# A change to a kernel

A Trainium2 kernel in Tile for eight cores. Each change is traced through the code before it is run; then its result is given, and at the end why.

## The inputs

From the reference program:

~~~python
D_MODEL = 1024
BATCH = 1
SEQ = 512
DEPTH = 2
GRID_W = 64
CTX_LEN = 256
N_MIXERS = 2
N_ATTN_LAYERS = (DEPTH + 1) // 2
N_SSM_LAYERS = DEPTH // 2
HEAD_DIM = 128
N_HEADS = D_MODEL // HEAD_DIM
N_KV_HEADS = 2
KV_REP = N_HEADS // N_KV_HEADS
Q_BLOCK = 128
ROPE_THETA = 10000.0
SSM_GROUP = 16
SSM_GROUPS = D_MODEL // SSM_GROUP
SSM_STATE = 64
STEP_MIN = 1e-3
STEP_MAX = 1e-1
D_FF = 2816
CONV_W = 3
N_MOD = 6
EPS = 1e-6
kernel_name = "hybrid_attn_s5_convffn_dit"
~~~

The reference program's inputs, by name, type and shape, before any split over the cores:

~~~text
x: bfloat16 [1, 512, 1024]
c: bfloat16 [1, 1024]
ctx: bfloat16 [1, 256, 1024]
c_ctx: bfloat16 [1024]
w_mod: bfloat16 [2, 1024, 6144]
b_mod: bfloat16 [2, 6144]
g_pre_mix: bfloat16 [2, 1024]
g_post_mix: bfloat16 [2, 1024]
g_pre_ffn: bfloat16 [2, 1024]
g_post_ffn: bfloat16 [2, 1024]
w_qkv: bfloat16 [1, 1024, 1536]
q_norm_g: bfloat16 [1, 128]
k_norm_g: bfloat16 [1, 128]
w_o: bfloat16 [1, 1024, 1024]
ssm_lambda_re: bfloat16 [1, 2, 64, 64]
ssm_lambda_im: bfloat16 [1, 2, 64, 64]
ssm_log_step: bfloat16 [1, 2, 64]
ssm_b_re: bfloat16 [1, 2, 64, 64, 16]
ssm_b_im: bfloat16 [1, 2, 64, 64, 16]
ssm_c_re: bfloat16 [1, 2, 64, 16, 64]
ssm_c_im: bfloat16 [1, 2, 64, 16, 64]
ssm_d: bfloat16 [1, 1024]
w_glu_a: bfloat16 [1, 1024, 1024]
w_glu_b: bfloat16 [1, 1024, 1024]
w_up: bfloat16 [2, 1024, 5632]
conv_w: bfloat16 [2, 3, 5632]
conv_b: bfloat16 [2, 5632]
w_down: bfloat16 [2, 2816, 1024]
~~~

## The kernel

This version passes the check below. Parts that the changes do not touch are left out, as marked.

~~~python
import math
import numpy as np
import concourse.bass as bass
from concourse import mybir
F32 = mybir.dt.float32
F16 = mybir.dt.float16
BF = mybir.dt.bfloat16
I32 = mybir.dt.int32
ACT = mybir.ActivationFunctionType
ALU = mybir.AluOpType
AX = mybir.AxisListType
GROUPS = [list(range(8))]
CORES = ("core_a", "core_b", "hbm")
EPS = 1e-6
KT = 8
NCTX, NLAT = 32, 64
FW = (128, 128, 96)
CTX, LAT = 0, 1
NS = (NCTX, NLAT)
def input_shard_spec():
    return {
        "c": (None, CORES),
        "c_ctx": (CORES,),
        "w_mod": (None, CORES, None),
# ... lines 25 to 56 left out
class K:
    def __init__(self, tc, ins, out):
        self.tc, self.nc, self.ins, self.out = tc, tc.nc, ins, out
# ... lines 60 to 62 left out
        self.pl, self.uid_mm = None, 0
        self.L = None
        self.parts = ((0, 3), (3, 6), (6, 8))
    def sync(self, inst, other):
        self.tc.add_manual_dep(
            inst.ins, other.ins.name,
            mybir.DependencyInfo(mybir.DependencyClass.Sync, mybir.DependencyReason.DATA), reason="gate")
    def table(self, name):
        self.nc.scalar.preload_act_table_set(name)
    def act(self, out, in_, func, **kw):
        return self.nc.scalar.activation(out, in_, func, **kw)
    def t(self, shape, dt, name, tag=None, pool=None, **kw):
        self.uid += 1
        pool = pool or self.sb
        return pool.tile(shape, dt, name=f"{name}_{self.uid}", tag=tag or f"{name}_{self.uid}", **kw)
# ... lines 78 to 83 left out
    def ps(self):
        self.uid += 1
        if self.pl is not None and self.uid_mm % 7 >= 3:
            p = self.pl.tile([128, 512], F32, name=f"mx_{self.uid}", tag="mx", bufs=4)
        else:
            p = self.pp.tile([128, 512], F32, name=f"mm_{self.uid}", tag="mm", bufs=3)
        self.uid_mm += 1
        return p
# ... lines 92 to 94 left out
    def psx(self):
        self.uid += 1
        return self.pp.tile([128, 512], F32, name=f"pre_{self.uid}", tag="pre", bufs=1)
    def psk(self):
        return self.ps()
    def coll(self, out, in_, kind, pat):
        with self.tc.collective(replica_groups=GROUPS, shared_outs=[out], sems=1) as cc:
            (r,) = cc.sems
            i = cc.remote_dma_broadcast_einops(out, in_, remote_sem=r, **{kind: pat})
            cc.wait_inc(r, i, acquire=[out])
    def block(self, outs):
        return self.tc.collective(replica_groups=GROUPS, shared_outs=outs, sems=len(outs))
    def send(self, cc, i, out, in_, kind):
        pat = {"repeat": "R p f -> S p R f", "rearrange": "R p S f -> S p R f"}[kind]
        n = cc.remote_dma_broadcast_einops(out, in_, remote_sem=cc.sems[i], **{kind: pat})
        cc.wait_inc(cc.sems[i], n, acquire=[out])
    def warm(self, n):
        p = self.psx()
        for _ in range(n):
            self.nc.tensor.matmul(p[:], lhsT=self.ones[:], rhs=self.wtile[:], start=True, stop=True)
    def allgather(self, out, in_):
        self.coll(out, in_, "repeat", "R p f -> S p R f")
    def alltoall(self, out, in_):
        self.coll(out, in_, "rearrange", "R p S f -> S p R f")
# ... lines 119 to 122 left out
    def run(self):
        tc, nc = self.tc, self.nc
        E = mybir.EngineType
        with tc.sbuf_pool(name="sb", bufs=1) as self.sb, tc.sbuf_pool(name="rot", bufs=2) as self.rot_pool, \
                tc.psum_pool(name="pp", bufs=1) as self.pp, \
                tc.manual_schedule(engines={E.PE, E.DVE, E.Activation, E.SP, E.Pool}):
          with tc.sbuf_pool(name="early", bufs=1) as self.E, tc.psum_pool(name="pe", bufs=1) as self.pe:
            self.setup()
            self.entry()
            self.qkv()
            V, P = nc.vector, nc.gpsimd
# ... lines 134 to 143 stand in the diff
            self.weights_sum(1)
            next(self.bc)
            self.wo(LAT, 1)
            bl = self.boundary(LAT, self.pwo[LAT], self.PM[0, 0], self.G[0, 1], self.S[0, 1], 0, cc, 2)
# ... lines 148 to 155 stand in the diff
            self.load_down(0, gate)
            self.conv_cols()
            upc = self.ffn_up(0, CTX)
            next(upc)
            next(bl)
            self.drain(bl)
            block.__exit__(None, None, None)
            self.mod_copy()
            self.mod_gather()
            self.weights_sum(2)
            self.pool_products(2)
            self.table("silu_and_others")
          with tc.sbuf_pool(name="late", bufs=1, reuse_waits="tile") as self.L, \
                  tc.psum_pool(name="pl", bufs=1, reuse_waits="tile") as self.pl:
            self.U = self.t([64, 8, 2, 16, 8], F16, "U", pool=self.L)
            P.memset(self.U[:].rearrange("p a b c d -> p (a b c d)"), 0.0)
            self.drain(upc)
            up = self.ffn_up(0, LAT)
            next(up)
            self.drain(self.ffn_down(0, CTX))
            self.mod_finish()
# ... lines 177 to 203 stand in the diff
            self.kernel(5, 0)
            next(el)
            self.table("gelu_apprx_tanh_and_others")
            self.kernel(6, 0)
            self.drain(el)
            self.kernel(7, 0)
            self.toeplitz()
            for b in range(2, 4):
                for r in range(2):
                    self.turn_weights(b, r)
            self.ssm()
            self.table("abs_reciprocal_sqrt_and_small")
            self.glu_end()
            self.table("silu_and_others")
            self.warm(10)
            self.drain(self.ffn_up(1, LAT))
            self.table("abs_reciprocal_sqrt_and_small")
            self.drain(self.ffn_down(1, LAT))
            self.warm(5)
            self.drain(self.ffn_end(1, LAT))
    def drain(self, g):
        for _ in g:
            pass
    def load(self, out, in_, gate=None, eng=None):
        d = (eng or self.nc.sync).dma_start(out=out, in_=in_)
        if gate is not None:
            self.sync(d, gate)
# ... lines 231 to 236 stand in the diff
        self.H = H = (slice(0, 64), slice(64, 128))
        aq, gq = nc.scalar, nc.gpsimd
        self.ones = t([128, 128], BF, "ones")
        nc.vector.memset(self.ones[:], 1.0)
        self.wtile = t([128, 512], BF, "wtile")
        nc.vector.memset(self.wtile[:], 0.0)
        self.eps = t([128, 3], F32, "eps")
        for i, v in enumerate((EPS, 4 * EPS, math.pi / 2)):
            nc.vector.memset(self.eps[:, i:i + 1], v)
        self.vr3 = t([16, 352], BF, "vr3", pool=self.E)
# ... lines 247 to 255 stand in the diff
        for d in range(2):
            for i, nm in enumerate(("ssm_lambda_im", "ssm_lambda_re")):
                self.load(self.lam[H[d], 1 - i, :], ins[nm][0][d].rearrange("g n -> n g"), eng=gq)
        for d in range(2):
            self.load(self.lst[H[d], :], ins["ssm_log_step"][0][d:d + 1, :].to_broadcast([64, 8]), eng=aq)
        self.c16 = t([128, 352], F16, "c16")
        self.load(self.c16[:], k16[:, 0:352])
        xo = t([96, 1024], BF, "xo", pool=self.E)
        self.xo = [xo[64:96, :], xo[0:64, :]]
        for s, nm in ((LAT, "x"), (CTX, "ctx")):
            self.load(self.xo[s], ins[nm][0][bass.ds(pid * NS[s], NS[s]), :])
        self.load(self.c32[:], k32[:])
        vr1 = t([112, 128], BF, "vr1", pool=self.E)
        self.load(vr1[0:96, :], ins["b_mod"].rearrange("l (m p) -> (l m) p", p=128))
        self.load(vr1[96:112, :], ins["g_pre_mix"].rearrange("l (k p) -> (l k) p", p=128))
        vr2 = t([51, 128], BF, "vr2", pool=self.E)
        self.ident, self.rotm, self.perm = (self.c16[:, a:b] for a, b in ((0, 128), (128, 256), (256, 352)))
        self.rope = t([128, 1024], F16, "rope", pool=self.E)
        self.cos, self.sin = self.rope[:, 0:512], self.rope[:, 512:1024]
# ... lines 275 to 285 left out
    def columns_late(self):
        nc = self.nc
        p = self.psx()
# ... lines 289 to 293 left out
        self.gd = self.gT[:, 66:67]
    def g(self, kind, l):
        o = 16 * kind + 8 * l
        return self.gT[:, o:o + 8]
    def load_qk(self, gate):
        ins, t, pid = self.ins, self.t, self.pid
        self.wqkv = t([128, KT, 3, 128], BF, "wqkv", pool=self.E)
        wq = ins["w_qkv"][0].rearrange("(k p) n -> p k n", p=128)
        kv = (pid // 4) * 128
        for i, o in ((1, kv + 1024), (0, pid * 128)):
            self.load(self.wqkv[:, :, i, :], wq[:, :, bass.ds(o, 128)], gate)
# ... lines 305 to 311 stand in the diff
        for j, nm in enumerate(("q_norm_g", "k_norm_g", "ssm_d")):
            self.load(vr2[48 + j:49 + j, :], ins[nm][:, :], gate)
        for h in range(2):
# ... lines 315 to 320 stand in the diff
                self.load(self.raw[self.H[d], i], self.ins[("ssm_b_re", "ssm_b_im")[i]][0][d].rearrange("g n c -> n g c"), eng=self.nc.gpsimd)
    def bulk(self, gate):
        nc, ins, t, pid, H = self.nc, self.ins, self.t, self.pid, self.H
        self.load(self.rope[:], self.k16[:, 352:], gate)
        self.load(self.wmb[:], ins["w_mod"][0][:, 2048:6144], gate)
        self.wo_w = t([128, 8, 1024], BF, "wo", tag="w16")
        src = ins["w_o"][0].rearrange("(k p) n -> p k n", p=128)
        for h in range(2):
            self.load(self.wo_w[:, 4 * h:4 * h + 4], src[:, 4 * h:4 * h + 4], gate)
        self.wu, self.wd = [], []
        self.load_up(0, gate)
        self.load_mod(gate, 0)
    def load_mod(self, gate, part):
        ins, t = self.ins, self.t
        if part == 0:
            self.wm1 = []
        for tag, a, b in ((("wma", 0, 2048), ("ut1", 5120, 6144)), (("wd", 2048, 5120),))[part]:
            tile = t([128, b - a], BF, "wmt", tag=tag)
            self.load(tile[:], ins["w_mod"][1][:, a:b], gate)
            self.wm1.append((tile, a, b))
    def load_ffn(self, l, gate):
        self.load_up(l, gate)
        self.load_down(l, gate)
    def load_up(self, l, gate):
        ins, t, pid = self.ins, self.t, self.pid
        wu = t([128, KT, 2, 352], BF, "wu", tag="wu")
        src = ins["w_up"][l].rearrange("(k p) n -> p k n", p=128)
        for h in (1, 0):
            self.load(wu[:, :, h, :], src[:, :, bass.ds(pid * 352 + 2816 * h, 352)], gate)
        self.wu.append(wu)
    def load_down(self, l, gate):
        ins, t = self.ins, self.t
        wd = t([128, 3, 1024], BF, "wd", tag="wd")
        self.load(wd[:, 0:2, :], ins["w_down"][l][0:256, :].rearrange("(k p) n -> p k n", p=128), gate)
        self.load(wd[0:96, 2, :], ins["w_down"][l][256:352, :], gate)
        self.wd.append(wd)
    def conv_cols(self):
        nc = self.nc
        self.cv = self.t([128, 48], F32, "cv")
        p = self.ps()
        for ft in range(3):
            w = FW[ft]
            nc.tensor.matmul(p[0:w, 16 * ft:16 * ft + 16], lhsT=self.vr3[:, 128 * ft:128 * ft + w], rhs=self.ident[0:16, 0:16], start=True, stop=True)
        nc.vector.tensor_copy(self.cv[:, 0:32], p[:, 0:32])
        nc.vector.tensor_copy(self.cv[0:96, 32:48], p[0:96, 32:48])
    def entry(self):
        nc, t, H = self.nc, self.t, self.H
        V = nc.vector
        self.raw = t([128, 2, 8, 16], BF, "raw")
        self.crow = t([128, 2, 2, 64], BF, "crow")
# ... lines 371 to 377 stand in the diff
        dt = t([128, 8], F32, "dt", pool=self.E)
        W = t([128, 3, 8], F32, "ssw", pool=self.E)
        self.warm(8)
        self.mod_gemv(0, 0, 2, [(self.wma, 0, 2048)])
        g = self.mod_send()
        self.load_qk(g)
        self.act(dt[:], self.lst[:], ACT.Exp)
        V.tensor_mul(W[:, 0], self.lam[:, 0], dt[:])
        V.scalar_tensor_tensor(W[:, 1], self.lam[:, 1], 1.0 / (2 * math.pi), dt[:], ALU.mult, ALU.mult)
        self.reduce_turns(W[:, 1], W[:, 1], 8)
        self.reduce_turns(W[:, 2], W[:, 1], 8, 16.0)
        rbs, xr, px = [], [], []
        for s in range(2):
            n = NS[s]
            p = self.ps()
            o = (64, 0)[s]
            for k in range(KT):
                nc.tensor.matmul(p[:, k * n:(k + 1) * n], lhsT=self.xo[s][:, 128 * k:128 * k + 128], rhs=self.ident[o:o + n, o:o + n], start=True, stop=True)
            px.append(p)
        sqs = [self.rt([128, KT * n], BF, "bsq%d" % n) for n in NS]
        for s in range(2):
            self.act(sqs[s][:], px[s][:, 0:KT * NS[s]], ACT.Square)
        for s in range(2):
            rbs.append(self.stat(sqs[s], NS[s]))
# ... lines 402 to 405 left out
        mag = self.mag = t([128, 8, 34], F32, "mag")
        ang = self.ang = t([128, 2, 8, 82], F32, "ang")
        f0, f1 = (ang[:, i].rearrange("p b c -> p (b c)") for i in range(2))
        nc.gpsimd.tensor_tensor(mag[:], b(0, 34), c(0, 34), ALU.mult)
        self.load_raw()
        V.tensor_tensor(ang[:, 0, :, 0:34], b(1, 34), c(0, 34), ALU.mult)
        V.tensor_tensor(ang[:, 0, :, 34:82], b(2, 48), c(34, 48), ALU.mult)
        self.S_rot, self.C_rot = ang[:, 0, :, 34:82], ang[:, 1, :, 34:82]
        k = self.t([128, 656], F32, "pk", pool=self.E)[:]
        for s in range(2):
            n = NS[s]
# ... lines 417 to 425 stand in the diff
        self.table("silu_and_others")
        for s in range(2):
            self.act(self.x[s][:], px[s][:, 0:KT * NS[s]], ACT.Identity)
        self.mod_finish()
        G, S = self.G[0, 0], self.S[0, 0]
        self.ev = [self.ev_tiles(s) for s in range(2)]
        with self.block([a[:] for e in self.ev for a in e]) as cc:
            for s in range(2):
                n = NS[s]
                v3 = lambda a: a.rearrange("p (k n) -> p k n", n=n)
                bk = lambda a: a[:, s, :].unsqueeze(2).to_broadcast([128, KT, n])
                h = t([128, KT, n], F16, "h", tag="h%d" % s, bufs=2)
# ... lines 438 to 452 stand in the diff
        pv = p[:, 0:(m1 - m0) * 16].rearrange("p (c s) -> p c s", s=2)
        for c in range((m1 - m0) * 8):
            o = (m0 * 8 + c) * 128
            w, a = next((w, a) for w, a, b in wm if a <= o < b)
            nc.tensor.matmul(pv[:, c, :], lhsT=w[:, o - a:o - a + 128], rhs=self.silu[:], start=True, stop=True)
        self.pend = (l, m0, m1, pv)
    def mod_copy(self):
        l, m0, m1, pv = self.pend
        mine = self.t([128, 2, (m1 - m0) * 8], F32, "modp")
        cp = self.nc.vector.tensor_copy(mine[:], pv.rearrange("p c s -> p s c"))
        self.pend = (l, m0, m1, mine)
# ... lines 464 to 494 left out
    def pre_vec(self, l, i):
        nc = self.nc
        g = self.G[l, i] = self.t([128, 2, 8], F32, "G")
        for s in range(2):
            nc.vector.scalar_tensor_tensor(g[:, s], self.modT[:, l, s, 3 * i + 1, :], 1.0, self.g(2 * i, l), ALU.add, ALU.mult)
        self.S[l, i] = self.modT[:, l, :, 3 * i, :]
# ... lines 501 to 508 left out
    def qkv(self):
        nc, t = self.nc, self.t
        self.qT, self.kT = [None, None], [None, None]
        self.v = t([128, 6, 128], BF, "v", pool=self.E)
        def proj(s, which, p, ks=range(KT)):
            n = NS[s]
            for k in ks:
                i = nc.tensor.matmul(p[:, 0:8 * n].rearrange("p (r n) -> p r n", n=n), lhsT=self.wqkv[:, k, which, :], rhs=self.evk(s, k), start=(k == 0), stop=(k == KT - 1))
            return i
        vt = t([128, 768], BF, "vt", pool=self.E)
        def values(s):
            p = self.ps()
            proj(s, 2, p)
            o, w = (0, 256) if s == CTX else (256, 512)
            self.act(vt[:, o:o + w], p[:, 0:w], ACT.Identity)
        def turn_values(a, b, e):
            p = self.ps()
# ... lines 526 to 528 left out
        def square(p):
            sq = self.rt([128, 512], BF, "sq", self.E)
            self.act(sq[:], p, ACT.Square)
            return sq
        def stat(sq):
            p2 = self.ps()
            nc.tensor.matmul(p2[:], lhsT=self.ones[:], rhs=sq[:], start=True, stop=True)
            rb = self.e2([128, 512], F32)
            self.rsqrt(rb[:], p2[:], 1.0 / 128)
            return rb
        def norm(p, which, rb, N):
            qn = t([128, N], F16, "qn", pool=self.E)
            nc.vector.scalar_tensor_tensor(qn[:], p, self.gq[:, which:which + 1], rb, ALU.mult, ALU.mult)
            return qn
        def rope(qn):
            p3 = self.ps()
            nc.tensor.matmul(p3[:], lhsT=self.rotm, rhs=qn[:], start=True, stop=True)
            a = self.rt([128, 512], F16, "ra", self.E)
            b = self.rt([128, 512], F16, "rbb", self.E)
            nc.vector.tensor_mul(a[:], qn[:], self.cos)
            nc.vector.tensor_mul(b[:], p3[:], self.sin)
            q = t([128, 512], F16, "qr", pool=self.E)
            nc.vector.tensor_add(q[:], a[:], b[:])
            return q
        def diag(m):
            nc.vector.reciprocal(m[:, 2:3], m[:, 1:2])
            dg = self.rt([128, 128], F16, "dgp", self.E)
            nc.vector.tensor_scalar(dg[:], self.ident, m[:, 2:3], None, ALU.mult)
            return dg
        def soften(pr, m, p):
            self.act(pr, p, ACT.Exp, bias=m[:, 0:1], accum_out=m[:, 1:2])
        send = [t([128, 8, n], BF, "os", pool=self.E) for n in NS]
        self.orecv = [t([128, 8, n], BF, "or") for n in NS]
        every = self.mod_slots(0, 2, 6)
# ... lines 563 to 568 stand in the diff
        next(bx)
        pc = self.ps()
        self.bulk(proj(CTX, 1, pc[:, 0:256]))
        proj(CTX, 0, pc[:, 256:512])
        sc = square(pc[:, 0:512])
        pl = [self.ps2(), self.ps2()]
        proj(LAT, 1, pl[0][:, 0:512], range(0, 4))
        self.columns_late()
        rc = stat(sc)
        proj(LAT, 1, pl[0][:, 0:512], range(4, 8))
        sk = square(pl[0][:, 0:512])
        proj(LAT, 0, pl[1][:, 0:512], range(0, 4))
        rk = stat(sk)
        proj(LAT, 0, pl[1][:, 0:512], range(4, 8))
        self.kT[CTX] = norm(pc[:, 0:256], 1, rc[:, 0:256], 256)
        self.qT[CTX] = norm(pc[:, 256:512], 0, rc[:, 256:512], 256)
# ... lines 585 to 593 stand in the diff
        psc = self.psx()
        mc = [self.rt([128, 3], F32, "mxc", self.E) for _ in range(2)]
        cs = [slice(256 * i, 256 * i + 256) for i in range(2)]
        prc = t([128, 512], F16, "prc", pool=self.E)
        for i in range(2):
            nc.tensor.matmul(psc[:, cs[i]], lhsT=self.qT[CTX][:, 128 * i:128 * i + 128], rhs=self.kT[CTX][:], start=True, stop=True)
        qn = norm(pl[1][:, 0:512], 0, rq[:], 512)
        pv = self.ps()
        proj(LAT, 2, pv, range(0, 2))
        self.qT[LAT] = rope(qn)
        proj(LAT, 2, pv, range(2, 6))
# ... lines 605 to 610 left out
        def scores(i):
            q = self.qT[LAT][:, 128 * i:128 * i + 128]
            p = sp[i] = self.ps2()
            nc.tensor.matmul(p[:, 256:512], lhsT=q, rhs=self.kT[CTX][:], start=True, stop=True)
            nc.tensor.matmul(p[:, 512:1024], lhsT=q, rhs=self.kT[LAT][:], start=True, stop=True)
# ... lines 616 to 618 left out
        def turn(i, dg):
            pts[i] = [self.ps(), self.ps()]
            for j in range(6):
                nc.tensor.matmul(pts[i][j // 3][:, 128 * (j % 3):128 * (j % 3) + 128], lhsT=prs[i][:, 128 * j:128 * j + 128], rhs=dg[:], start=True, stop=True)
        def turn_ctx():
            p = self.ps()
# ... lines 625 to 627 left out
        def mix_ctx(pt):
            pTc = t([128, 4, 128], F16, "pTc", pool=self.E)
            self.act(pTc[:].rearrange("p a b -> p (a b)"), pt[:], ACT.Identity)
            p = self.psx()
# ... lines 632 to 635 left out
        def leave_ctx(p):
            self.act(send[CTX][:].rearrange("p a b -> p (a b)"), p[:, 0:256], ACT.Identity)
            self.send(cc, 1, self.orecv[CTX][:], send[CTX][:], "rearrange")
        def copy_out(i, j):
            if i not in pTs:
                pTs[i] = self.rt([128, 6, 128], F16, "pT", self.E)
            self.evac(j, pTs[i][:, 3 * j:3 * j + 3, :].rearrange("p a b -> p (a b)"), pts[i][j][:, 0:384])
        def mix(i):
            p = po[i] = self.psx()
            for kt in range(6):
                nc.tensor.matmul(p[:, 0:128], lhsT=self.v[:, kt, :], rhs=pTs[i][:, kt, :], start=(kt == 0), stop=(kt == 5))
        def leave(i):
            return self.act(send[LAT][:, 2 * i:2 * i + 2, :].rearrange("p a b -> p (a b)"), po[i][:, 0:128], ACT.Identity)
        pTs, po = {}, {}
        def tile(i):
            pr = prs[i] = self.rt([128, 768], F16, "pr", self.E)
# ... lines 652 to 656 left out
        proj(LAT, 2, pv, range(6, 8))
        tile(0)
        self.act(vt[:, 256:768], pv[:], ACT.Identity)
        self.mod_gemv(0, 2, 6, [(self.wmb, 2048, 6144)])
# ... lines 661 to 664 left out
        self.send(cc, 0, every[:], self.mine(), "repeat")
# ... lines 666 to 670 left out
        for i in range(1, 6):
# ... lines 672 to 696 left out
            if i == 3:
                self.drain(bx)
                self.pwo = [[], []]
                self.wo(CTX, 0)
        self.send(cc, 2, self.orecv[LAT][:], send[LAT][:], "rearrange")
        block.__exit__(None, None, None)
        self.wo(CTX, 1)
        self.table("abs_reciprocal_sqrt_and_small")
        self.mod_finish()
    def wo(self, s, half):
        nc = self.nc
        n = NS[s]
        p = self.ps()
        for i in range(4):
            m = 4 * half + i
# ... lines 712 to 720 stand in the diff
        self.rsqrt(rb[:], p[:, 0:n], 1.0 / 1024, eps)
        return rb
    def post(self, s, zs, PM, eps):
        nc = self.nc
        n = NS[s]
        v3 = lambda a: a.rearrange("p (k n) -> p k n", n=n)
# ... lines 727 to 742 stand in the diff
        yield 1
    def boundary(self, s, zs, PM, G, S, eps, cc=None, first=0):
        nc, t = self.nc, self.t
        n = NS[s]
        v3 = lambda a: a.rearrange("p (k n) -> p k n", n=n)
        parts = [slice(0, 4), slice(4, 8)] if s == LAT else [slice(0, 8)]
        bk = lambda a, ks: a[:, s, ks].unsqueeze(2).to_broadcast([128, ks.stop - ks.start, n])
        bt = lambda a, ks: a.unsqueeze(1).to_broadcast([128, ks.stop - ks.start, n])
        yield from self.post(s, zs, PM, eps)
        zm, rb = self.zm, self.rb
        xn = t([128, KT * n], F32, "xn", tag="x%d" % s, bufs=2)
        sq2 = self.rt([128, KT * n], BF, "bsq%d" % n)
        for ks in parts:
            c = slice(ks.start * n, ks.stop * n)
            nc.vector.tensor_tensor(v3(zm[:, c]), v3(zm[:, c]), bt(rb[:], ks), ALU.mult)
# ... lines 758 to 760 left out
        yield 1
        xg = self.rt([128, KT * n], BF, "zm%d" % n)
        nc.vector.tensor_tensor(v3(xg[:]), v3(xn[:]), bk(G, slice(0, 8)), ALU.mult)
        rb2 = self.stat(sq2, n)
        yield 1
        self.h = h = t([128, KT, n], F16, "h", tag="h%d" % s, bufs=2)
        for i, ks in enumerate([slice(0, 4), slice(4, 8)] if cc else [slice(0, 8)]):
            x3 = v3(xg[:])[:, ks]
            nc.vector.tensor_tensor(x3, x3, bt(rb2[:], ks), ALU.mult)
            self.hgate = nc.vector.tensor_tensor(h[:, ks], x3, bk(S, ks), ALU.add)
            if cc:
                self.send_h(cc, first + i, s, i, h)
    def ev_tiles(self, s):
        return [self.t([128, 8, 4 * NS[s]], F16, "ev", tag="ev%d%d" % (s, i)) for i in range(2)]
    def evk(self, s, k):
        return self.ev[s][k // 4][:].rearrange("p r (k n) -> p r k n", n=NS[s])[:, :, k % 4, :]
    def send_h(self, cc, i, s, half, h):
        self.send(cc, i, self.ev[s][half][:], h[:, 4 * half:4 * half + 4, :].rearrange("p k n -> p (k n)"), "repeat")
    def ffn_up(self, l, s):
        nc, t = self.nc, self.t
        n = NS[s]
# ... lines 782 to 784 left out
        def gate(ft, ys):
            w = FW[ft]
            eng = nc.gpsimd if s == LAT and ft < 2 else nc.vector
# ... lines 788 to 790 left out
        for ft in range(3):
# ... lines 792 to 795 left out
            def mm(h, ks):
                if h not in pp:
                    pp[h] = self.ps()
                for k in ks:
                    i = nc.tensor.matmul(pp[h][0:w, 0:N].rearrange("p (r n) -> p r n", n=n), lhsT=self.wu[l][:, k, h, 128 * ft:128 * ft + w], rhs=self.evk(s, k), start=(k == 0), stop=(k == KT - 1))
                    if l == 0 and s == LAT and (ft, h) in ((0, 0), (2, 1)) and k == 0:
                        self.late_loads(i, ft)
            if ft == 0:
                mm(1, range(4))
                mm(0, range(4))
                if l == 0 and s == CTX:
                    yield "first"
            for h in (1, 0):
                mm(h, range(4 if ft == 0 else 0, KT))
# ... lines 810 to 813 left out
                nc.vector.scalar_tensor_tensor(y[0:w, 1:N], p[0:w, 0:N - 1], col(3 * l), y[0:w, 1:N], ALU.mult, ALU.add)
                nc.vector.scalar_tensor_tensor(y[0:w, 0:N - 1], p[0:w, 1:N], col(3 * l + 2), y[0:w, 0:N - 1], ALU.mult, ALU.add)
                ys.append(y)
                if ft and h == 1:
                    gate(ft - 1, prev)
            prev = ys
            if ft < 2:
                yield ft
        gate(2, prev)
    def late_loads(self, gate, ft):
        if ft == 0:
            self.wg = []
        nm, kw = (("w_glu_b", dict(pool=self.L)), ("w_glu_a", dict(tag="w16")))[ft // 2]
        w = self.t([128, 8, 1024], BF, "wg", **kw)
        src = self.ins[nm][0].rearrange("(k p) n -> p k n", p=128)
# ... lines 829 to 835 stand in the diff
        parts = self.parts
        rec = [t([128, 8, (b - a) * n], BF, "dr", tag="dr%d%d" % (s, i), pool=self.L) for i, (a, b) in enumerate(parts)]
        snd = [t([128, 8, b - a, n], BF, "ds", tag="ds%d" % i, pool=self.L) for i, (a, b) in enumerate(parts)]
        p = {}
        def mm(m, fts):
            if m not in p:
                p[m] = self.ps()
            for ft in fts:
                w = FW[ft]
                nc.tensor.matmul(p[m][:, 0:N], lhsT=self.wd[l][0:w, ft, 128 * m:128 * m + 128], rhs=self.ut[s][0:w, ft, :], start=(ft == 0), stop=(ft == 2))
            if 2 in fts:
                self.evac(1 if s == CTX else m + 1, snd[m // 3][:, :, m % 3, :], p[m][:, 0:N].rearrange("p (r n) -> p r n", n=n))
# ... lines 848 to 854 stand in the diff
            yield 0
            for i, (a, b) in enumerate(parts):
# ... lines 857 to 862 stand in the diff
        def total(i, a, b):
            def f():
                p = self.ps()
                for r in range(8):
                    nc.tensor.matmul(p[:, 0:(b - a) * n], lhsT=self.ident, rhs=self.rec[s][i][:, r, :], start=(r == 0), stop=(r == 7))
                return p[:, 0:(b - a) * n]
# ... lines 869 to 881 stand in the diff
        zm, rb = self.zm, self.rb
        xb = self.rt([128, KT * n], BF, "bsq%d" % n)
        allx = [t([64, 8, 512], BF, "allx", tag=tg) for tg in ("w16", "wm")]
        out = self.out[0].rearrange("(r t) d -> t r d", r=8)
        with self.block([a[:] for a in allx]) as cc:
            for half in range(2):
                h = slice(256 * half, 256 * half + 256)
                nc.vector.tensor_tensor(v3(zm[:, h]), v3(zm[:, h]), rb[:].unsqueeze(1).to_broadcast([128, 4, n]), ALU.mult)
                nc.vector.tensor_add(xb[:, h], self.x[s][:, h], zm[:, h])
                p = self.ps()
                for k in range(4):
# ... lines 893 to 896 left out
                self.send(cc, half, allx[half][:], fin[:], "repeat")
        for half in range(2):
            nc.sync.dma_start(out=out[:, :, 512 * half:512 * half + 512], in_=allx[half][:])
    def reduce_turns(self, out, in_, w, m=1.0):
        V = self.nc.vector
        k = self.t([128, w], F32, "pk", pool=self.E)[:]
        if m == 1.0:
            V.tensor_scalar(k, in_, 12582912.0, 12582912.0, ALU.add, ALU.subtract)
        else:
            V.tensor_scalar(k, in_, m, 12582912.0, ALU.mult, ALU.add)
            V.tensor_scalar(k, k, 12582912.0, None, ALU.subtract)
        V.scalar_tensor_tensor(out, in_, m, k, ALU.mult, ALU.subtract)
    def pole_powers(self):
        nc, t, H = self.nc, self.t, self.H
        V = nc.vector
        PW = self.PW = t([128, 2, 8, 34], F32, "PW")
        V.tensor_mul(PW[:, 0], self.mag[:], self.ang[:, 1, :, 0:34])
        V.tensor_mul(PW[:, 1], self.mag[:], self.ang[:, 0, :, 0:34])
        f = self.f = t([128, 8, 8], F32, "ff")
        a_re, a_im, den, nr, fr, fi, t1, t2 = (f[:, i] for i in range(8))
        for d in range(2):
            V.tensor_copy(f[H[d], 0:2], PW[H[d], :, :, (1, 16)[d]])
        lre, lim = self.lam[:, 0], self.lam[:, 1]
        V.tensor_mul(t1, lre, lre)
        V.tensor_mul(t2, lim, lim)
        V.tensor_scalar(nr, a_re, -1.0, None, ALU.add)
        V.tensor_add(den, t1, t2)
        V.tensor_mul(t1, nr, lre)
        V.reciprocal(den, den)
        V.tensor_mul(t2, a_im, lim)
        V.tensor_mul(fi, a_im, lre)
        V.tensor_add(fr, t1, t2)
        V.tensor_mul(t1, nr, lim)
        V.tensor_mul(fr, fr, den)
        V.tensor_sub(fi, fi, t1)
        V.tensor_mul(fi, fi, den)
    def input_matrix(self):
        t, raw, H = self.t, self.raw, self.H
        V = self.nc.vector
        bx = self.rt([128, 2, 2, 8, 16], F32, "y0")
        BX = self.BX = t([128, 2, 2, 8, 16], F16, "BX")
# ... lines 938 to 940 left out
        yield
        V.tensor_sub(BX[:, 0, 0], bx[:, 0, 0], bx[:, 1, 1])
        V.tensor_add(BX[:, 0, 1], bx[:, 0, 1], bx[:, 1, 0])
        yield
        V.tensor_copy(BX[:, 1, 1], BX[:, 0, 0])
        V.tensor_scalar(BX[:, 1, 0], BX[:, 0, 1], -1.0, None, ALU.mult)
        yield
        BZ = self.BZ = t([128, 2, 2, 8, 16], F16, "BZ")
# ... lines 949 to 951 left out
    def output_matrix(self):
        nc = self.nc
        CX = self.CX = self.t([128, 2, 2, 8, 16], F16, "CX")
        p = self.psx()
# ... lines 956 to 959 left out
        self.Kall = self.t([16, 31, 8, 16], F16, "Kall")
        self.Wc = self.t([128, 2, 8, 18, 16], F16, "Wc")
        self.WT = self.t([128, 2, 8, 2, 128], F16, "WT")
        self.q = {}
    def products(self, eng, b, w):
# ... lines 965 to 968 left out
        for i in range(2):
            x, pw = X[:, i, r][:, gs, :], self.PW[:, i, gs, a:a + n]
            if w < 2:
                q = self.t([128, 2, 18, 16], F16, "q", tag="q", bufs=16)
                eng.tensor_tensor(q[:], x.unsqueeze(2).to_broadcast([128, 2, n, 16]), pw.unsqueeze(3).to_broadcast([128, 2, n, 16]), ALU.mult)
            else:
                q = self.t([128, 2, 2, 16, 8], F16, "q", tag="q", bufs=16)
                for h in range(2):
                    eng.tensor_tensor(q[:, :, h], x.unsqueeze(3).to_broadcast([128, 2, 16, 8]), pw[:, :, 8 * h:8 * h + 8].unsqueeze(2).to_broadcast([128, 2, 16, 8]), ALU.mult)
            self.q[b, w].append(q)
    def pool_products(self, n):
        for _ in range(n):
            self.products(self.nc.gpsimd, *self.todo.pop(0))
    def weights_sum(self, b):
        for r in range(2):
            q = self.q[b, r]
            self.nc.vector.tensor_tensor(self.Wc[:, r, 2 * b:2 * b + 2], q[0][:], q[1][:], ALU.add)
    def turn_weights(self, b, r):
        p = self.psk()
        q = self.q[b, 2 + r]
        for g in range(2):
            for h in range(2):
                for i in range(2):
                    self.nc.tensor.matmul(p[:, 128 * (2 * g + h):128 * (2 * g + h) + 128], lhsT=q[i][:, g, h].rearrange("p a b -> p (a b)"), rhs=self.ident, start=(i == 0), stop=(i == 1))
        self.evac(1 if b < 2 else r, self.WT[:, r, 2 * b:2 * b + 2].rearrange("p a b c -> p (a b c)"), p[:])
    def kernel(self, g, e=1):
        p = self.psk()
        for lo, hi, terms in ((0, 240, ((1, 32),)), (240, 256, ((1, 272), (0, 0))), (256, 496, ((0, 16),))):
            mm = [(d, o, r) for d, o in terms for r in range(2)]
            for i, (d, o, r) in enumerate(mm):
                self.nc.tensor.matmul(p[0:16, lo:hi], lhsT=self.BZ[:, d, r, g, :], rhs=self.Wc[:, r, g].rearrange("p a b -> p (a b)")[:, o:o + hi - lo], start=(i == 0), stop=(i == len(mm) - 1))
        self.evac(1 - e, self.Kall[:, :, g, :], p[0:16, 0:496].rearrange("p (a b) -> p a b", b=16))
    def scan_coefficients(self):
        V, H = self.nc.vector, self.H
# ... lines 1003 to 1008 left out
    def toeplitz(self):
        M = [self.t([128, 2048], F16, "ev", tag="ev1%d" % h) for h in range(2)]
        self.M = [m[:].rearrange("p (t g c) -> p t g c", t=16, g=8) for m in M]
        K = self.Kall[:]
        for h in range(2):
            win = bass.AP(K.tensor, K.offset + (15 - 8 * h) * 128, [K.ap[0], [-128, 8], [1, 2048]])
            self.load(M[h][:], win)
    def ssm(self):
        nc, t, H = self.nc, self.t, self.H
        V = nc.vector
        uc, ul = (u[:].rearrange("p a b -> p (a b)") for u in self.u)
        U = self.U
        e = 0
        for u, q in ((uc, slice(0, 16)), (ul, slice(32, 64))):
            u3 = u.rearrange("p (q j) -> p q j", j=16)
            for jb in range(4):
                p = self.ps()
# ... lines 1026 to 1031 left out
        ub = t([128, 8, 2, 96], F16, "ub", tag="dr10", pool=self.L)
        for gb in range(4):
            p = self.ps()
# ... lines 1035 to 1039 left out
        Y = t([32, 16, 8, 16], BF, "Y", tag="wma")
        St = t([128, 2, 8, 32], F16, "St", pool=self.L)
        pv = []
        for b in range(2):
            p = self.ps()
# ... lines 1045 to 1050 left out
            pv.append(p)
        po = [self.ps() for _ in range(4)]
# ... lines 1053 to 1065 left out
        def unturn(ga, gb):
            gg = self.rt([128, 2, 4, 48], F32, "sl")
            V.tensor_tensor(gg[:, 0], ga[:, 0], gb[:, 1], ALU.add)
            V.tensor_tensor(gg[:, 1], ga[:, 1], gb[:, 0], ALU.subtract)
            return gg
        def scan(b, gg):
            hs[b] = self.rt([128, 2, 4, 48], F32, "hs", self.L)
            V.tensor_tensor_scan(fl(hs[b][:]), fl(self.D0[:, b]), fl(gg[:]), 0.0, ALU.mult, ALU.add)
        def turned(b):
            gs = slice(4 * b, 4 * b + 4)
            ha, hb = (self.rt([128, 2, 4, 32], F32, "h%d" % i, self.L) for i in range(2))
# ... lines 1077 to 1083 left out
        def states(b, ha, hb):
            gs = slice(4 * b, 4 * b + 4)
            for r, op in ((0, ALU.subtract), (1, ALU.add)):
# ... lines 1087 to 1096 left out
        vs = self.rt([128, 2, 4, 48], F32, "hs", self.L)
# ... lines 1098 to 1115 left out
        py = self.ps()
# ... lines 1117 to 1120 left out
        for i in range(2):
            h = slice(256 * i, 256 * i + 256)
            qs = slice(16 * i, 16 * i + 16)
            V.scalar_tensor_tensor(yt[:, h].rearrange("p (q j) -> p q j", j=16), ul[:, h].rearrange("p (q j) -> p q j", j=16), self.gd, py[:].rearrange("p (j q) -> p q j", q=32)[:, qs], ALU.mult, ALU.add)
            self.act(gs[:].rearrange("p a b -> p (a b)")[:, h], yt[:, h], ACT.Gelu_apprx_tanh)
        gr = self.rt([128, 8, 64], BF, "zm64")
        self.alltoall(gr[:], gs[:])
        self.warm(6)
        def glu(p, w, ms):
            for i, m in enumerate(ms):
                for k in range(KT):
                    nc.tensor.matmul(p[:, 64 * i:64 * i + 64], lhsT=w[:, k, 128 * m:128 * m + 128], rhs=gr[:, k, :], start=(k == 0), stop=(k == KT - 1))
            return p
        pb = glu(self.ps(), self.wg[1], range(8))
# ... lines 1135 to 1137 left out
        for i in range(2):
            pa = glu(self.ps(), self.wg[0], range(4 * i, 4 * i + 4))
            z = self.rt([128, 256], F32, "y%d" % i)
            V.scalar_tensor_tensor(z[:], th[:, 256 * i:256 * i + 256], 1.0, pa[:, 0:256], ALU.add, ALU.mult)
            self.z2.append((z[:], 4 * i, 4 * i + 4))
    def glu_end(self):
        self.ev[LAT] = self.ev_tiles(LAT)
        with self.block([a[:] for a in self.ev[LAT]]) as cc:
            self.drain(self.boundary(LAT, self.z2, self.PM[1, 0], self.G[1, 1], self.S[1, 1], 1, cc, 0))
def kernel(tc, ins, outs):
    K(tc, ins, outs[0]).run()
~~~

## The check

Each version is built for the chip and then run in the instruction-level simulator with its race detector on. The run must end, and the outputs must be finite and agree with the reference within bounds. A version can fail by a data race, a semaphore race, a deadlock, NaN or inf, wrong values, a read of memory that it has not written, or a refusal by the build. The simulator fills memory that was never written with NaN and refuses most reads of bytes that still belong to an earlier tile. Tile gives a tile its slot at its first write; tiles of one tag take their slots in the order in which the code first writes them, while other ready work may be reordered; a deadlock over slots is found when the kernel is built.

## Change 1, to the kernel above

~~~diff
--- before.py
+++ after.py
@@ -134,10 +134,10 @@
             self.ev = [self.ev_tiles(s) for s in range(2)]
             block = self.block([a[:] for e in self.ev for a in e])
             cc = block.__enter__()
+            self.weights_sum(0)
             self.bc = self.boundary(CTX, self.pwo[CTX], self.PM[0, 0], self.G[0, 1], self.S[0, 1], 0, cc, 0)
             self.pool_products(4)
             next(self.bc)
-            self.weights_sum(0)
             next(self.bc)
             self.wo(LAT, 0)
             next(self.bc)
@@ -148,8 +148,8 @@
             self.drain(self.bc)
             gate = self.hgate
             next(bl)
+            next(bl)
             self.turn_weights(0, 0)
-            next(bl)
             self.turn_weights(0, 1)
             next(bl)
             self.mod_gemv(1, 0, 6, self.wm1)
@@ -177,27 +177,32 @@
             self.weights_sum(3)
             self.scan_coefficients()
             self.drain(up)
-            self.table("abs_reciprocal_sqrt_and_small")
-            down = self.ffn_down(0, LAT)
-            next(down)
-            self.kernel(0, 0)
-            self.drain(down)
             ec = self.ffn_end(0, CTX)
             next(ec)
             next(ec)
+            self.table("abs_reciprocal_sqrt_and_small")
+            uc = self.t([128, 8, NCTX], F16, "u", pool=self.L)
+            down = self.ffn_down(0, LAT, uc)
+            next(down)
             next(ec)
+            next(ec)
+            next(down)
+            next(ec)
+            next(down)
+            self.drain(ec)
+            self.send(self.cc, 3, uc[:], self.h[:], "rearrange")
+            self.u = [uc]
+            self.drain(down)
             self.turn_weights(1, 0)
-            next(ec)
+            self.turn_weights(1, 1)
+            self.kernel(0, 0)
             self.kernel(1)
-            next(ec)
-            self.turn_weights(1, 1)
-            self.drain(ec)
+            self.kernel(2, 0)
             self.pool_products(2)
             el = self.ffn_end(0, LAT)
             next(el)
             next(el)
             next(el)
-            self.kernel(2, 0)
             self.kernel(3, 0)
             next(el)
             self.kernel(4, 0)
@@ -231,6 +236,10 @@
         return d
     def setup(self):
         nc, ins, t = self.nc, self.ins, self.t
+        self.table("silu_and_others")
+        self.wma = t([128, 2048], BF, "wma", tag="wma")
+        self.wmb = t([128, 4096], BF, "wmb", tag="wm")
+        self.load(self.wma[:], ins["w_mod"][0][:, 0:2048])
         self.pid = pid = nc.sync.partition_id()
         n16, n32 = _consts()
         k16, k32 = nc.inline_tensor(n16, name="k16"), nc.inline_tensor(n32, name="k32")
@@ -247,9 +256,6 @@
         self.cvec = t([128, 2], BF, "cvec")
         self.load(self.cvec[:, 0:1], ins["c_ctx"].rearrange("(p f) -> p f", f=1), eng=aq)
         self.load(self.cvec[:, 1:2], ins["c"].rearrange("o (p f) -> p (o f)", f=1), eng=aq)
-        self.wma = t([128, 2048], BF, "wma", tag="wma")
-        self.wmb = t([128, 4096], BF, "wmb", tag="wm")
-        self.load(self.wma[:], ins["w_mod"][0][:, 0:2048])
         self.lst = t([128, 8], BF, "lst")
         self.lam = t([128, 2, 8], BF, "lam")
         self.c32 = t([128, n32.shape[1]], F32, "c32", pool=self.E)
@@ -305,7 +311,6 @@
         for i in range(2):
             for d in range(2):
                 self.load(self.crow[:, i, d, :], ins[("ssm_c_re", "ssm_c_im")[i]][0][d].rearrange("g c n -> (g c) n"), gate)
-        self.load(self.wqkv[:, :, 2, :], wq[:, :, bass.ds(kv + 1280, 128)], gate)
         vr2, vr3 = self.vr2, self.vr3
         for j, nm in enumerate(("g_post_mix", "g_pre_ffn", "g_post_ffn")):
             self.load(vr2[16 * j:16 * j + 16, :], ins[nm].rearrange("l (k p) -> (l k) p", p=128), gate)
@@ -315,6 +320,9 @@
             cols = bass.ds(pid * 352 + 2816 * h, 352)
             self.load(vr3[8 * h:8 * h + 6, :], ins["conv_w"].rearrange("l t f -> (l t) f")[:, cols], gate)
             self.load(vr3[8 * h + 6:8 * h + 8, :], ins["conv_b"][:, cols], gate)
+    def load_v(self, gate):
+        wq = self.ins["w_qkv"][0].rearrange("(k p) n -> p k n", p=128)
+        self.load(self.wqkv[:, :, 2, :], wq[:, :, bass.ds((self.pid // 4) * 128 + 1280, 128)], gate)
     def load_raw(self):
         for i in range(2):
             for d in range(2):
@@ -371,7 +379,6 @@
         self.modT = t([128, 2, 2, 6, 8], F32, "modT")
         self.G, self.S, self.PM = {}, {}, {}
         self.ev = [None, None]
-        self.table("silu_and_others")
         silu = self.silu = t([128, 2], F16, "silu")
         self.act(silu[:], self.cvec[:], ACT.Silu)
         self.table("natural_log_exp_and_others")
@@ -417,9 +424,6 @@
             a = self.rt([128, KT * n], F16, "zm%d" % n)
             V.tensor_tensor(a[:].rearrange("p (k n) -> p k n", n=n), px[s][:, 0:KT * n].rearrange("p (k n) -> p k n", n=n), rbs[s][:].unsqueeze(1).to_broadcast([128, KT, n]), ALU.mult)
             xr.append(a)
-            if s == 0:
-                V.tensor_scalar(k, f0, 12582912.0, 12582912.0, ALU.add, ALU.subtract)
-        V.tensor_sub(f0, f0, k)
         self.columns_copy()
         self.x = [t([128, KT * n], F32, "x0", tag="x%d" % s, bufs=2) for s, n in enumerate(NS)]
         self.act(mag[:], mag[:], ACT.Exp)
@@ -438,15 +442,17 @@
                 for half in range(2):
                     ks = slice(4 * half, 4 * half + 4)
                     V.tensor_tensor(v3(xr[s][:])[:, ks], v3(xr[s][:])[:, ks], bk(G)[:, ks], ALU.mult)
-                    V.tensor_tensor(h[:, ks], v3(xr[s][:])[:, ks], bk(S)[:, ks], ALU.add)
+                    hop = V.tensor_tensor(h[:, ks], v3(xr[s][:])[:, ks], bk(S)[:, ks], ALU.add)
                     self.send_h(cc, 2 * s + half, s, half, h)
+        self.load_v(hop)
+        V.tensor_scalar(k, f0, 12582912.0, 12582912.0, ALU.add, ALU.subtract)
+        V.tensor_sub(f0, f0, k)
         inside = 2 * math.pi * (1.0 - 4e-7)
         self.act(f1, f0, ACT.Abs)
         self.act(f0, f0, ACT.Sin, scale=inside)
         self.act(f1, f1, ACT.Sin, scale=-inside, bias=self.eps[:, 2:3])
         self.table("abs_reciprocal_sqrt_and_small")
         self.two_step = False
-        self.pole_powers()
     def mod_gemv(self, l, m0, m1, wm, p=None):
         nc = self.nc
         p = p or self.psx()
@@ -563,6 +569,7 @@
         block = self.block([every[:], self.orecv[CTX][:], self.orecv[LAT][:]])
         cc = block.__enter__()
         self.output_matrix()
+        self.pole_powers()
         self.todo = [(b, w) for b in range(4) for w in range(4)]
         self.pool_products(2)
         bx = self.input_matrix()
@@ -585,9 +592,9 @@
         next(bx)
         sq = square(pl[1][:, 0:512])
         kn = norm(pl[0][:, 0:512], 1, rk[:], 512)
+        self.kT[LAT] = rope(kn)
         rq = stat(sq)
         self.table("exp_and_others")
-        self.kT[LAT] = rope(kn)
         values(CTX)
         next(bx)
         self.pool_products(2)
@@ -712,9 +719,11 @@
             for k in range(KT):
                 nc.tensor.matmul(p[:, i * n:(i + 1) * n], lhsT=self.wo_w[:, k, 128 * m:128 * m + 128], rhs=self.orecv[s][:, k, :], start=(k == 0), stop=(k == KT - 1))
         self.pwo[s].append((p[:, 0:4 * n], 4 * half, 4 * half + 4))
+    def ps_stat(self, s):
+        return self.psx() if s == CTX and self.pl is not None else self.ps()
     def stat(self, sq, n, eps=0):
         nc = self.nc
-        p = self.ps()
+        p = self.ps_stat(NS.index(n))
         for k in range(KT):
             nc.tensor.matmul(p[:, 0:n], lhsT=self.ones[:], rhs=sq[:, k * n:(k + 1) * n], start=(k == 0), stop=(k == KT - 1))
         rb = self.rt([128, n], BF, "rstd%d" % n)
@@ -727,16 +736,23 @@
         sq = self.rt([128, KT * n], BF, "bsq%d" % n)
         zm = self.rt([128, KT * n], BF, "zm%d" % n)
         p = None
+        behind = []
+        def stat():
+            a, b = behind.pop(0)
+            for k in range(a, b):
+                nc.tensor.matmul(p[:, 0:n], lhsT=self.ones[:], rhs=sq[:, k * n:(k + 1) * n], start=(k == 0), stop=(k == KT - 1))
         for i, (z, a, b) in enumerate(zs):
             z = z() if callable(z) else z
             c = slice(a * n, b * n)
             self.act(sq[:, c], z, ACT.Square)
             nc.vector.tensor_tensor(v3(zm[:, c]), v3(z), PM[:, s, a:b].unsqueeze(2).to_broadcast([128, b - a, n]), ALU.mult)
-            if i == len(zs) - 1:
-                yield 1
-            p = p or self.ps()
-            for k in range(a, b):
-                nc.tensor.matmul(p[:, 0:n], lhsT=self.ones[:], rhs=sq[:, k * n:(k + 1) * n], start=(k == 0), stop=(k == KT - 1))
+            p = p or self.ps_stat(s)
+            if len(behind) and s == LAT:
+                stat()
+            behind.append((a, b))
+        yield 1
+        while behind:
+            stat()
         rb = self.rt([128, n], BF, "rstd%d" % n)
         self.rsqrt(rb[:], p[:, 0:n], 1.0 / 1024, eps)
         self.zm, self.rb = zm, rb
@@ -829,7 +845,7 @@
         for h in range(2):
             self.load(w[:, 4 * h:4 * h + 4], src[:, 4 * h:4 * h + 4], gate)
         self.wg.insert(0, w)
-    def ffn_down(self, l, s):
+    def ffn_down(self, l, s, extra=None):
         nc, t = self.nc, self.t
         n = NS[s]
         N = 8 * n
@@ -848,7 +864,8 @@
         if s == CTX:
             self.rec = {}
         self.rec[s] = rec
-        with self.block([r[:] for r in rec]) as cc:
+        with self.block([r[:] for r in rec] + ([] if extra is None else [extra[:]])) as cc:
+            self.cc = cc
             for ft in range(2):
                 for m in range(6):
                     mm(m, (ft,))
@@ -857,6 +874,8 @@
                 for m in range(a, b):
                     mm(m, (2,) if m < 6 else (0, 1, 2))
                 self.send(cc, i, rec[i][:], snd[i][:].rearrange("p r m n -> p r (m n)"), "rearrange")
+                if extra is not None and i < 2:
+                    yield 0
     def ffn_end(self, l, s):
         nc, t = self.nc, self.t
         n = NS[s]
@@ -869,13 +888,12 @@
             return f, a, b
         zs = [total(i, a, b) for i, (a, b) in enumerate(self.parts)]
         if l == 0:
-            if s == CTX:
-                self.u = []
             yield 0
             yield from self.boundary(s, zs, self.PM[0, 1], self.G[1, 0], self.S[1, 0], 0)
-            u = t([128, 8, n], F16, "u", pool=self.L)
-            self.alltoall(u[:], self.h[:])
-            self.u.append(u)
+            if s == LAT:
+                u = t([128, 8, n], F16, "u", pool=self.L)
+                self.alltoall(u[:], self.h[:])
+                self.u.append(u)
             return
         v3 = lambda a: a.rearrange("p (k n) -> p k n", n=n)
         self.drain(self.post(s, zs, self.PM[1, 1], 0))
~~~

### Trace

1. Hunks in order.
 - run, early: `weights_sum(0)` moves ahead of `boundary(CTX…)` and `pool_products(4)`; the second `next(bl)` moves ahead of `turn_weights(0, 0)` (tags "q", "mm").
 - run, late: `ffn_end(0, CTX)` interleaves with `ffn_down(0, LAT, uc)`; `uc` joins that collective at index 3; turn_weights(1,*) and kernels 0 to 2 move (tags "mm", "mx", "pre").
 - setup: the `silu_and_others` preload and the `wma` load move to the front.
 - load_qk/load_v: slice 2 of `wqkv` is loaded later, gated on `hop`.
 - entry: the rounding of `f0` moves past the h sends; `pole_powers` leaves entry.
 - qkv: `pole_powers` follows `output_matrix`; `rope(kn)` precedes `stat(sq)`.
 - `ps_stat`, `stat`, `post`: CTX statistics use "pre" when `pl` exists; the statistic matmuls trail.
 - ffn_down/ffn_end: extra output, `self.cc`, two new yields; the CTX alltoall is removed.

2. `weights_sum(0)` reads `self.q[0, 0]` and `self.q[0, 1]`. `todo` is `[(b, w) …]`, and the first `pool_products(2)` in `qkv` pops (0,0) and (0,1). `Wc` is made in `output_matrix`. Both exist before the move, and the sum now frees four of the 16 "q" buffers sooner.

3. Can generator state be mixed up in the early block? `post` yields once after its loop and once after `self.zm, self.rb = zm, rb`. For `bl`, call 1 ends at the first yield, call 2 sets zm/rb, call 3 picks them up in `zm, rb = self.zm, self.rb`. Only `turn_weights` lies between calls 2 and 3, and `bc` was drained earlier. The number of `next(bl)` calls is unchanged.

4. The new `post`, by hand. CTX with three parts: `behind` grows to (0,3),(3,6),(6,8); after the yield `while behind` runs k = 0..7 in order, start at k=0, stop at k=7. LAT: i=0 queues (0,3); i=1 runs (0,3); i=2 runs (3,6); after the yield (6,8). The inner `stat` reads `p` at call time, after `p = p or self.ps_stat(s)`. The group owns its bank, so no other start clears its written-bits under the Trainium skill's PSUM rule. With two parts of four, LAT runs (0,4) then (4,8). All sums are complete before `self.rsqrt`.

5. Is "mm" (3 slots) oversubscribed in the early block? Writes in order: pwo CTX 0 and 1, CTX statistic, wo(LAT,0), second CTX statistic, wo(LAT,1), LAT statistic, turn_weights. Both CTX pwo tiles are last read in call 1 of `bc`; each statistic ends at its rsqrt. When `bl` writes its statistic, the live tiles are two LAT pwo and that one: three. `turn_weights(0, 0)` writes after call 2, when all three have had their last read. It fits.

6. Late order against the yields. ec: call 1 `yield 0`; call 2 totals and squares; call 3 statistic and rsqrt; call 4 through `sq2`; call 5 second statistic; drain writes `h`. down: call 1 partial m 0..5; call 2 send 0; call 3 send 1; drain m 6,7, send 2 and block exit. The code runs ec 1,2; down 1; ec 3,4; down 2; ec 5; down 3; ec drain; send 3; down drain. `self.h` is the CTX h at `self.send(self.cc, 3, …)`, and `self.cc` is the LAT block's, set at down call 1 after the CTX down was already drained. The block is still open there.

7. PSUM during this. Down call 1 holds six consecutive `ps()` tiles out of the cycle 3 "mm" + 4 "mx". Does ec ask for a slot that only down can release? Its three totals are written and last read in ec call 2, before down call 1. Call 3 and call 5 both go through `ps_stat`: `self.psx() if s == CTX and self.pl is not None`. The "pre" tile of call 3 is finished at its rsqrt before call 5 writes the next. Down call 2 frees m 0..2, call 3 frees m 3..5, then m 6,7 take two. No tag exceeds its slots. The kernels that used `ps()` now come after the drain.

8. "pre" users before: `mod_gemv(1, 0, 6…)` holds it until `mod_copy`, which is in the early block. Between them only LAT `bl` takes statistics, and LAT uses `ps()`. `mod_finish` precedes `ffn_end`; its body is left out, but no other holder of "pre" is printed in the interval.

9. The collective. Outs are rec0, rec1, rec2, uc, so `sems=len(outs)` is 4 and index 3 belongs to `uc`. Each semaphore gets one send. Sends go 0,1,3,2 on every core alike, so a wait for 3 needs only earlier work of peers: h depends on rec[CTX], received in a block already closed. No cross-core cycle. The pattern "R p S f -> S p R f" with `h` [128,8,32] and `uc` [128,8,32] F16 is the removed alltoall's. `uc` has its own tag in pool L, made before the block that declares it. Other callers pass `extra=None` and see the old yields. `self.u = [uc]` then LAT's append gives the order `ssm` unpacks.

10. Activation tables: ec call 2 now runs `ACT.Square` before the rsqrt preload. The Trainium skill says a pass puts a load before every activation that needs one, so at worst it costs time. `rsqrt` in call 3 follows the preload.

11. setup: `t`, `nc`, `ins` are bound on the line before; `wma` needs no `pid`. Tags are unchanged, and `mod_gemv` reads the tile much later.

12. load_v: offset `(pid // 4) * 128 + 1280` equals `kv + 1280`. It is traced before any `proj(s, 2, …)`, so the DMA is ordered ahead of `values(CTX)`. Can the gate make a cycle on SP? `hop` needs the modulation gather and xr, all traced earlier; nothing traced before `hop` needs slice 2. `hop` is bound in the loop and has `.ins` as `hgate` does.

13. `f0`: `k` is still the [128,656] tile; the printed lines between its creation and new use never rebind `k` (only strings and `ks`). Nothing between reads `ang`. Abs and Sin follow `V.tensor_sub(f0, f0, k)`.

14. `pole_powers` writes `PW` and `f`. Printed readers: `products` via the `pool_products(2)` two lines later. `input_matrix` is built after it. `output_matrix` lies before it; its printed lines touch neither `PW` nor `f`, and lines 956 to 959 are left out.

15. `rope(kn)` before `stat(sq)`: `kn` is made one line above; the rope PSUM tile ends at `tensor_mul(b…)`, the statistic's at rsqrt. `rq` still precedes the exp preload, and no new square is taken between `sq` and its statistic.

16. "q" buffers late: `turn_weights(1, 0)` and `(1, 1)` still precede `pool_products(2)`, so the release order suffices. Kernels 0 to 2 read Wc groups of b = 0 and 1, summed earlier.

17. No fault found. The riskiest access is the remote write into `uc` through the open LAT block, closed by `[r[:] for r in rec] + … [extra[:]]` with its own fourth semaphore; next is PSUM pressure, closed by `ps_stat` taking "pre". The forecast is a pass, with the unseen lines of `output_matrix` and the collective's treatment of the late send as residual risk.

Verdict before the run: it passes the check (chance of passing: 86 in 100).

### Result

The version passed the check.

## Why change 1 passed

A near version deadlocked:

~~~text
concourse.bass_interp.DeadlockException: Deadlock detected!
Tile mx_279_1405 (needed by I-1456, InstMatmult from kernel.py::741) is waiting for a slot of tag 'mx' of pool 'pl' (bufs=4); all of that tag's slots are held by mx_290_1440, mx_291_1442, mx_292_1444, mx_293_1446.
If the tiles on a line above must be live at the same time, raise bufs= for their tag or give some of them another tag.
Core 0, ins I-1457, InstMatmult from kernel.py::741 deadlocked waiting for instruction I-1456, InstMatmult from kernel.py::741 to start in instruction I-1457
[cut]
~~~

From that version to this one:

~~~diff
--- before.py
+++ after.py
@@ -720,7 +720,9 @@
                 nc.tensor.matmul(p[:, i * n:(i + 1) * n], lhsT=self.wo_w[:, k, 128 * m:128 * m + 128], rhs=self.orecv[s][:, k, :], start=(k == 0), stop=(k == KT - 1))
         self.pwo[s].append((p[:, 0:4 * n], 4 * half, 4 * half + 4))
+    def ps_stat(self, s):
+        return self.psx() if s == CTX and self.pl is not None else self.ps()
     def stat(self, sq, n, eps=0):
         nc = self.nc
-        p = self.ps()
+        p = self.ps_stat(NS.index(n))
         for k in range(KT):
             nc.tensor.matmul(p[:, 0:n], lhsT=self.ones[:], rhs=sq[:, k * n:(k + 1) * n], start=(k == 0), stop=(k == KT - 1))
@@ -745,5 +747,5 @@
             self.act(sq[:, c], z, ACT.Square)
             nc.vector.tensor_tensor(v3(zm[:, c]), v3(z), PM[:, s, a:b].unsqueeze(2).to_broadcast([128, b - a, n]), ALU.mult)
-            p = p or self.ps()
+            p = p or self.ps_stat(s)
             if len(behind) and s == LAT:
                 stat()
~~~

The weak spot is the CTX statistic inside the open LAT down-projection. `p = p or self.ps_stat(s)` creates its tile in the second `next(ec)`, but for CTX `behind` holds every matmul back until after `yield 1`. The first write therefore comes in the third call, after `next(down)` has written six partial-sum tiles.

The case is decided by the rule, stated under the check, that a tile gets its slot at its first write. The near version had `p = p or self.ps()`. Its message fits: mx_279 was named early, yet mx_290 to mx_293 already held all four "mx" slots. Those four are down's partials for m = 1 to 4: counting names on from mx_279, two totals, `uc`, three `rec` and three `snd` tiles take 280 to 288, and the six partials take 289 to 294, of which the three-"mm", four-"mx" cycle makes 290 to 293 "mx". They are released only after `mm(m, (2,)…)` completes them and `evac` reads them, in code later than the waiting matmuls I-1456 and I-1457, the all-ones matmuls in `post`. With PE listed in `tc.manual_schedule`, and so held to the written order, that is a cycle, and a deadlock over slots is found when the kernel is built.

Here `self.psx()` takes the single "pre" slot, which no printed line holds then: `mod_copy` and `mod_finish` come earlier. The call-3 tile ends at its `rsqrt` before call 5 writes the next "pre" tile. LAT runs `stat()` inside the loop, and no down generator is then open.

On a chip. No chip run of this version is shown, and a pass in the simulator leaves that open.

The trace in hindsight. The forecast was right, and step 7 decided it: it asked whether ec wants a slot only down can release, and closed that with `self.psx() if s == CTX and self.pl is not None`. It did not say that the tile is created in call 2 but first written in call 3, the exact point of the near version's deadlock.



Recounted: six partials, four "mx" slots, three "mm" slots, four semaphores, CTX ranges (0,3), (3,6), (6,8). Steps 8 and 14 rested partly on left-out lines (`mod_finish` and `output_matrix`); the pass settles those doubts for the simulator, and with them the late send of `uc` from step 9.

To carry over. When a generator's matmuls are moved behind a yield, take the slot count of its PSUM tile at the first write, not at the tile call. Count which tiles of that tag the interleaved generator then holds, and whether their release depends on work that comes later on the same engine.
